# A change to a kernel

A Trainium2 kernel in raw Bass. Each change is traced through the code before it is run; then its result is given, and at the end why.

## The inputs

From the reference program:

~~~python
D_MODEL = 1024
BATCH = 1
SEQ = 512
DEPTH = 1
D_RNN = 1280
N_RNN_BLOCKS = 10
RNN_BLOCK = D_RNN // N_RNN_BLOCKS
RNN_CONV_WIDTH = 4
LRU_C = 8.0
N_HEADS = 8
HEAD_DIM = 128
D_ATTN = N_HEADS * HEAD_DIM
Q_BLOCK = 128
D_FF = 3 * D_MODEL
FFN_CONV_WIDTH = 3
RMS_EPS = 1e-6
SPLIT_SIZES = (D_RNN, D_RNN, D_ATTN, D_ATTN, D_ATTN, N_HEADS, 2 * D_MODEL)
D_IN = sum(SPLIT_SIZES)
N_MOD = 6
kernel_name = "hybrid_rglru_fox_convffn_adaln"
_drawn_inputs = setup_inputs
def setup_inputs(seed: int = 0) -> dict:
    key = jax.random.key(seed)
    ks = iter(jax.random.split(key, 40))
    nrm = lambda shape, s: jax.random.normal(next(ks), shape, jnp.float32) * s
    L = DEPTH
    a0 = jax.random.uniform(next(ks), (L, D_RNN), jnp.float32, 0.9, 0.999)
    return {
        "x": nrm((BATCH, SEQ, D_MODEL), 1.0),
        "c": nrm((BATCH, D_MODEL), 1.0),
        "w_ada": nrm((L, D_MODEL, N_MOD * D_MODEL), D_MODEL ** -0.5),
        "b_ada": nrm((L, N_MOD * D_MODEL), 0.01),
        "g_norm1": 1.0 + nrm((L, D_MODEL), 0.02),
        "w_in": nrm((L, D_MODEL, D_IN), D_MODEL ** -0.5),
        "w_rnn_conv": nrm((L, RNN_CONV_WIDTH, D_RNN), RNN_CONV_WIDTH ** -0.5),
        "b_rnn_conv": nrm((L, D_RNN), 0.01),
        "w_lru_a": nrm((L, N_RNN_BLOCKS, RNN_BLOCK, RNN_BLOCK), RNN_BLOCK ** -0.5),
        "b_lru_a": nrm((L, D_RNN), 0.01),
        "w_lru_i": nrm((L, N_RNN_BLOCKS, RNN_BLOCK, RNN_BLOCK), RNN_BLOCK ** -0.5),
        "b_lru_i": nrm((L, D_RNN), 0.01),
        "lru_lambda": jnp.log(a0) - jnp.log1p(-a0),
        "b_fgate": 3.0 + nrm((L, N_HEADS), 0.1),
        "w_proj_rnn": nrm((L, D_RNN, D_MODEL), D_RNN ** -0.5),
        "w_proj_attn": nrm((L, D_ATTN, D_MODEL), D_ATTN ** -0.5),
        "w_out": nrm((L, D_MODEL, D_MODEL), D_MODEL ** -0.5),
        "g_norm2": 1.0 + nrm((L, D_MODEL), 0.02),
        "w_ffn_up": nrm((L, D_MODEL, 2 * D_FF), D_MODEL ** -0.5),
        "w_ffn_conv": nrm((L, FFN_CONV_WIDTH, D_FF), FFN_CONV_WIDTH ** -0.5),
        "b_ffn_conv": nrm((L, D_FF), 0.01),
        "w_ffn_down": nrm((L, D_FF, D_MODEL), D_FF ** -0.5),
        "w_ada_final": nrm((D_MODEL, 2 * D_MODEL), D_MODEL ** -0.5),
        "b_ada_final": nrm((2 * D_MODEL,), 0.01),
        "g_final": 1.0 + nrm((D_MODEL,), 0.02),
    }
def setup_inputs(seed=0):
    import zlib
    import numpy as np
    out = dict(_drawn_inputs(seed))
    spreads = {}
    factors = {'b_ada': 3.691,
     'g_norm1': 5.088,
     'b_rnn_conv': 8.0,
     'b_lru_a': 35.389,
     'b_lru_i': 31.582,
     'b_fgate': 64.0,
     'g_norm2': 4.952,
     'b_ffn_conv': 37.322,
     'b_ada_final': 5.46,
     'g_final': 9.714}
    for name, (base, spread) in spreads.items():
        noise = np.random.default_rng([zlib.crc32(name.encode()), seed]).standard_normal(out[name].shape)
        drawn = base * np.exp(spread * noise) if base else spread * noise
        out[name] = __import__('jax').numpy.asarray(drawn.astype(out[name].dtype))
    for name, factor in factors.items():
        out[name] = (out[name] * factor).astype(out[name].dtype)
    return out
~~~

## The kernel

This version passes the check below. Parts that the changes do not touch are left out, as marked.

~~~python
import concourse.bass as bass
from concourse import mybir
from contextlib import ExitStack
FP32 = mybir.dt.float32
F32R = mybir.dt.float32r
BF16 = mybir.dt.bfloat16
ACT = mybir.ActivationFunctionType
ALU = mybir.AluOpType
AX_X = mybir.AxisListType.X
ds = bass.ds
P = 128
T = 512
NB = T // P
D = 1024
KD = D // P
DR = 1280
NR = DR // P
H = 8
DFF = 3 * D
NF = DFF // P
# ... lines 21 to 40 left out
V_BADA = 0
V_G1 = V_BADA + 5 * KD
V_CW = V_G1 + KD
V_ROWS_A = V_CW + 4 * NR
V_CB = V_ROWS_A
V_BA, V_BI, V_LAM = V_CB + NR, V_CB + 2 * NR, V_CB + 3 * NR
# ... lines 47 to 49 left out
V_FB = V_FW + 3 * NF
V_END = V_FB + NF
M_SH1, M_SC1, M_GT1, M_SH2, M_SC2 = (KD * v for v in range(5))
N_COLS, N_START = 10, 4
def hybrid_block(nc, x, c, w_ada, b_ada, g_norm1, w_in, w_rnn_conv, b_rnn_conv, w_lru_a, b_lru_a,
# ... lines 55 to 58 left out
    with ctx:
        def sem(name):
            return ctx.enter_context(nc.semaphore(name))
# ... lines 62 to 64 left out
        def at(name, kb, shape, dtype=FP32):
            return nc.alloc_sbuf_tensor_at(name, shape, dtype, offset=base + int(kb * KB))
        HI, LO = 0, 1
# ... lines 68 to 90 left out
        wsplit_r0 = at("wsplit_r0", 96, [P, 2, 2048], F32R)
        wraw_r0 = at("wraw_r0", 184, [P, 2048])
# ... lines 93 to 106 stand in the diff
        prob = at("prob", 178, [P, 2, 1280])
        nFb = at("nFb", 188, [P, 2, T])
        mt = at("mt", 180, [P, 2, T])
        xn = at("xn", 178, [P, 2, D])
        htmp2 = at("htmp2", 186, [P, 2, T])
        g1row = at("g1row", 194, [P, D])
# ... lines 113 to 118 left out
        bc = at("bc", 178, [P, 3, D])
        g_rows = at("g_rows", 190, [P, D])
        o_nat = at("o_nat", 80, [P, NB, D])
        x2 = at("x2", 96, [P, NB, D])
# ... lines 123 to 125 left out
        vrows = at("vrows", 192, [P, 3, P])
        ident = at("ident", 200, [P, P])
# ... lines 128 to 133 stand in the diff
        fl1 = at("fl1", 203.5, [P, NB, H])
        fl2 = at("fl2", 203.75, [P, NB, H])
# ... lines 136 to 147 left out
        sp_m8, sp_p4 = cols(106, NR), cols(116, NR)
        ss3 = cols(136, 2 * NB)
# ... lines 150 to 161 stand in the diff
        w_pr_v = w_proj_rnn[0].rearrange("(k p) n -> p k n", p=P)
        w_pa_v = w_proj_attn[0].rearrange("(k p) n -> p k n", p=P)
# ... lines 164 to 178 left out
        ada_first_loaded = [sem(f"ada_first_loaded{n}") for n in range(2 * N_START)]
# ... lines 180 to 182 left out
        g1_loaded = sem("g1_loaded")
# ... lines 184 to 186 left out
        bc_loaded = sem("bc_loaded")
# ... lines 188 to 196 left out
        consts = sem("consts")
# ... lines 198 to 210 left out
        gs_done = sem("gs_done")
        h_tmp = sem("h_tmp")
# ... lines 213 to 221 stand in the diff
        fw_lo = sem("fw_lo")
        fl_mm = sem("fl_mm")
# ... lines 224 to 262 left out
        ya_lo = sem("ya_lo")
# ... lines 264 to 267 left out
        bc_done = sem("bc_done")
# ... lines 269 to 310 left out
        def wait_from(eng, s, value):
            if not isinstance(value, int) or value > 0:
                eng.wait_ge(s, value)
# ... lines 314 to 316 left out
        S_AT = [(2, 0), (4, 0), (2, P), (3, 0)]
# ... lines 318 to 321 left out
        PT_AT = {0: (5, 0, 0), 1: (6, 0, 4 * P), 3: (6, 3 * P, 7 * P), 2: (4, 2 * P, 8 * P)}
# ... lines 323 to 333 left out
        def _(sp):
            def load(c0, i, src, k, n, stride=2):
                s = c0 % 2
                sp.wait_ge(w_lo, c0 + 1 + stride * i)
                sp.dma_start(wraw[:, s, 0:k * n].rearrange("p (k n) -> p k n", k=k), src)\
                  .then_inc(w_loaded[s], 16)
            def load_ada(idx, src, raw=(ada_raw[:, 0], ada_raw[:, 1])):
                for s in range(2):
# ... lines 342 to 349 stand in the diff
                g, v, q = n // 4, n // 2 % 2, n % 2
                if n >= 6:
                    sp.wait_ge(ada_mm, 1)
                sp.dma_start(ada_first[:, n % 6],
                             cols_of(w_ada_v, (D if v == 0 else 0) + T * g, T)[:, 4 * q:4 * q + 4, :])\
                  .then_inc(ada_first_loaded[n], 16)
            def load_half(raw, col, half, loaded):
                sp.dma_start(raw[:, 1024 * half:1024 * half + 1024].rearrange("p (k n) -> p k n", k=4),
                             cols_of(w_in_v, col, 256)[:, 4 * half:4 * half + 4, :]).then_inc(loaded, 16)
            sp.dma_start(ccol, c[0].rearrange("(k p) -> p k", p=P), allow_slow_non_contiguous=True)\
              .then_inc(c_loaded, 16)
            for b in range(NB):
                sp.dma_start(x_nat[:, b], x_v[:, b]).then_inc(x_loaded[b], 16)
            def rows(a, r0, src, n):
                sp.dma_start(vrows[r0:r0 + n, a], src).then_inc(vec_loaded, 16)
# ... lines 365 to 384 left out
            def load_lru(blocks):
                sp.dma_start(lru_raw[:, 0], w_la_v[:, blocks, :]).then_inc(lru_loaded, 16)
                sp.dma_start(lru_raw[:, 1], w_li_v[:, blocks, :]).then_inc(lru_loaded, 16)
            sp.wait_ge(ada_mm, 2)
            load_lru(ds(0, 2))
            load(C_RNN + 1, 1, cols_of(w_in_v, COL_GR + 256, 256), KD, 256)
            sp.wait_ge(lru_lo, 2)
            load_lru(ds(2, 2))
            with sp.Fori(2, NR // 2) as i:
                load(C_RNN, i, cols_of(w_in_v, COL_XR + 256 * i, 256), KD, 256)
                load(C_RNN + 1, i, cols_of(w_in_v, COL_GR + 256 * i, 256), KD, 256)
                sp.wait_ge(lru_lo, 1 + i)
# ... lines 397 to 404 left out
            load(C_MIX + 14, 0, cols_of(w_pr_v, 6 * P, P), NR, P)
            load(C_MIX + 15, 0, cols_of(w_pr_v, 7 * P, P), NR, P)
            load_ada2(4)
            def load_nF(i4):
                row = nF_dram.rearrange("(a h) t -> a (h t)", a=1)[:, ds(i4 * (T // 2), 2 * T)]
                sp.dma_start(nFb[:, :, :].rearrange("p h t -> p (h t)"), row.broadcast_to([P, 2 * T]))\
                  .then_inc(nF_loaded, 16)
# ... lines 412 to 418 stand in the diff
                if i4 == 4:
                    sp.wait_ge(fl_step, 7)
                    sp.dma_start(nF_dram, nF[:, :]).then_inc(nF_stored, 16)
                    sp.wait_ge(nF_stored, 16)
                    load_nF(0)
                load(C_ATT, i4, cols_of(w_in_v, COL_Q + 64 * i4, 256), KD, 256, 1)
                load(C_ATT + 1, i4, cols_of(w_in_v, COL_K + 64 * i4, 256), KD, 256, 1)
                load(C_ATT + 2, i4, cols_of(w_in_v, COL_V + 64 * i4, 256), KD, 256, 1)
                sp.wait_ge(s_add, 2 * i4)
                load_nF(i4)
            for i in range(1, H // 2):
                load_step(4 * i)
# ... lines 431 to 438 stand in the diff
            for half in range(2):
                sp.dma_start(wraw_o[:, half].rearrange("p (k n) -> p k n", k=4),
                             w_out_v[:, 4:8, T * half:T * half + T]).then_inc(wo_loaded[half], 16)
            sp.wait_ge(w_used, whole(C_PRA + 3))
            sp.dma_start(x1_nat[:, :, :], x_v).then_inc(xr_loaded, 16)
            def load_up(i):
                load(C_UP, i, cols_of(w_up_v, 256 * i, 256), KD, 256)
                load(C_UP + 1, i, cols_of(w_up_v, DFF + 256 * i, 256), KD, 256)
            load_up(0)
            for idx in range(10, 12):
                load_up(idx - 9)
                load_ada(idx, cols_of(w_ada_v, T * idx, T))
# ... lines 451 to 457 stand in the diff
                load(C_DOWN, i, rows_of[:, 0:2], 2, D)
                load(C_DOWN + 1, i, rows_of[:, 2:4], 2, D)
            load(C_END - 2, 0, w_dn_v[:, NF - 8:NF - 6, :], 2, D)
            sp.wait_ge(act_lo, 8)
            for n in range(2):
                u0 = NF - 4 + 2 * n
                sp.dma_start(wraw_x[:, n].rearrange("p (k n) -> p k n", k=2), w_dn_v[:, u0:u0 + 2, :])\
                  .then_inc(wx_loaded[n], 16)
            load(C_END - 1, 0, w_dn_v[:, NF - 6:NF - 4, :], 2, D)
            for b in range(NB):
                for half in range(2):
                    sp.wait_ge(o_done, 2 * b + half + 1)
                    cs = slice(T * half, T * half + T)
                    sp.dma_start(out_v[:, b, cs], o_nat[:, b, cs]).then_inc(out_stored, 16)
            sp.wait_ge(out_stored, 16 * 2 * NB)
        @block.gpsimd
        def _(pool):
            pool.memset(ident[:, :], 0.0).then_inc(consts, 1)
            pool.memset(maskf[:, :], 0.0).then_inc(consts, 1)
            pool.wait_ge(consts, 2)
            pool.affine_select(out=ident[:, :], in_=ident[:, :], compare_op=ALU.not_equal, fill=1.0,
                               base=0, pattern=[[-1, P]], channel_multiplier=1).then_inc(consts, 1)
            pool.affine_select(out=maskf[:, :], in_=maskf[:, :], compare_op=ALU.is_ge, fill=MASKED,
                               base=0, pattern=[[-1, P]], channel_multiplier=1).then_inc(consts, 1)
            pool.memset(ones[:, :], 1.0).then_inc(consts, 1)
            pool.memset(onesrow[:, :], 1.0).then_inc(consts, 1)
            pool.wait_ge(consts, 5)
            pool.tensor_copy(ones_r[:, :], ones[:, :]).then_inc(consts, 1)
        @block.scalar
        def _(ae):
# ... lines 488 to 525 left out
            def h_high(k):
                ae.wait_ge(gs_done, 1 + k // 4)
                wait_from(ae, h_lo, k - 1)
                ae.activation(htmp[:, k % 2], xT_out[:, k], ACT.Identity, scale=gs1[:, k:k + 1],
                              bias=mod[:, M_SH1 + k:M_SH1 + k + 1]).then_inc(h_tmp, 1)
# ... lines 531 to 545 left out
            def conv_first(i, t):
# ... lines 547 to 553 left out
                col = t + 2 * i
                ae.activation(xc[i % 2][:, t], ps[:, t if i else 4 + t, :], ACT.Identity,
                              scale=vec[:, V_CW + 3 * NR + col:V_CW + 3 * NR + col + 1],
                              bias=vec[:, V_CB + col:V_CB + col + 1]).then_inc(conv0, 1)
# ... lines 558 to 563 left out
            def sigmoids(i):
# ... lines 565 to 568 left out
                for t in range(2):
                    ae.activation(ig[i % 2][:, t], ps[:, 6 + t, :], ACT.Sigmoid,
                                  bias=vec[:, V_BI + t + 2 * i:V_BI + t + 2 * i + 1]).then_inc(sig_done, 1)
                for t in range(2):
                    ae.activation(rg[:, t], ps[:, 4 + t, :], ACT.Sigmoid,
                                  bias=vec[:, V_BA + t + 2 * i:V_BA + t + 2 * i + 1]).then_inc(sig_done, 1)
# ... lines 575 to 778 left out
            for b in range(1, NB):
                x1_squares(b)
# ... lines 781 to 791 stand in the diff
                ae.wait_ge(w_used, c0 + 1 + 2 * i)
# ... lines 793 to 798 left out
            def up_step(i, following, weights=True):
                if weights:
                    hi(C_UP + 1, i)
                for t in range(2):
# ... lines 803 to 807 left out
                    ae.activation(cv[:, t], ps[:, t, :], ACT.Identity,
                                  scale=vec[:, ds(V_FW + 2 * NF + t + 2 * i, 1)],
                                  bias=vec[:, ds(V_FB + t + 2 * i, 1)]).then_inc(fconv0, 1)
# ... lines 811 to 840 left out
        def _(ve):
            F = FP32
# ... lines 843 to 847 left out
            def ada_first_sums(g, v, some=None):
                acc = (ada_acc, ada_acc2)[v]
                ks = ADA_DVE[g, v]
                before = ada_summed(g, v)
                for n, k in enumerate(ks):
# ... lines 853 to 858 left out
                    if n == 0:
                        if g:
                            ve.wait_ge(ada_mm, v + 1)
                        ve.tensor_scalar(acc[:, :], w, cact[:, k:k + 1], None, ALU.mult).then_inc(ada_part, 1)
# ... lines 863 to 866 left out
            def ada_first_store(g, between=None):
                a, b = 4 * g, 4 * g + 4
                ve.wait_ge(ada_mm, 2 * g + 1)
                ve.scalar_tensor_tensor(gs1[:, a:b], ps[:, 7, a:b], 1.0, vec[:, V_BADA + KD + a:V_BADA + KD + b],
                                        ALU.add, ALU.add).then_inc(ada_out, 1)
                ve.wait_ge(ada_out, 2 * g + 1)
                ve.tensor_tensor(gs1[:, a:b], gs1[:, a:b], vec[:, V_G1 + a:V_G1 + b], ALU.mult).then_inc(ada_sum, 1)
                if between:
                    between()
                ve.wait_ge(ada_mm, 2 * g + 2)
                ve.tensor_tensor(mod[:, M_SH1 + a:M_SH1 + b], ps[:, 6, a:b],
                                 vec[:, V_BADA + a:V_BADA + b], ALU.add).then_inc(ada_out, 1)
                ve.wait_ge(ada_sum, g + 1)
                ve.wait_ge(ada_out, 2 * g + 2)
                ve.sem_inc(gs_done, 1)
            def ada_some(idx, k0, k1, raw, acc):
                before = 8 * (idx - N_START) + ADA_FIRST
                for k in range(k0, k1):
                    w = raw[k // 4][:, k % 4]
# ... lines 886 to 931 stand in the diff
                  .then_inc(mean, 1)
                ve.wait_ge(summed, 2 * b + 2)
                ve.wait_ge(mean, 2 * b + 1)
                ve.scalar_tensor_tensor(m[:, b:b + 1], ss[:, 2 * b + 1:2 * b + 2], 1.0 / D, m[:, b:b + 1],
                                        ALU.mult, ALU.add).then_inc(mean, 1)
            def rsqrt_block(r, m, b, mean, rooted, done):
# ... lines 938 to 947 left out
                ve.scalar_tensor_tensor(rb, t, 1.5, rb, ALU.add, ALU.mult).then_inc(done, 1)
# ... lines 949 to 961 left out
            ve.sem_inc(lru_lo, 1)
# ... lines 963 to 968 stand in the diff
            ve.wait_ge(ms1_sum, NB)
            ve.tensor_scalar(ss1, ss1, 1.0 / D, EPS, ALU.mult, ALU.add).then_inc(ms1_mean, 1)
# ... lines 971 to 1038 left out
            def conv(i, t):
                ve.wait_ge(conv0, 2 * i + t + 1)
                xt = xc[i % 2][:, t]
                for d in range(1, 4):
                    if d > 1:
                        ve.wait_ge(conv_tap, 6 * i + 3 * t + d - 1)
                    col = V_CW + (3 - d) * NR + t + 2 * i
# ... lines 1046 to 1183 left out
            def scores_add(i, t):
# ... lines 1185 to 1189 left out
                for turn, qb in enumerate(S_ORDER):
                    n = P * (qb + 1)
                    bank, a = S_AT[qb]
# ... lines 1193 to 1195 left out
                    if qb:
                        ve.scalar_tensor_tensor(pr[:, 0:n - P], ps[:, bank, a:a + n - P], nfq, nFb[:, t, 0:n - P],
                                                ALU.subtract, ALU.add).then_inc(s_below, 1)
                    if turn == 0:
                        ve.wait_ge(nf_masked, 2 * (i - 1) + t + 1)
                    ve.scalar_tensor_tensor(pr[:, n - P:n], ps[:, bank, a + n - P:a + n], nfq, nFm[t][:, qb],
                                            ALU.subtract, ALU.add).then_inc(s_add, 1)
# ... lines 1203 to 1205 left out
                    ve.tensor_reduce(nmx[:, t, qb:qb + 1], pr, AX_X, ALU.max, negate=True).then_inc(s_max, 1)
# ... lines 1207 to 1213 left out
            def probs_lo(i, t):
                for g, (bank, a, n, to) in enumerate(PT_EVAC):
                    ve.wait_ge(pt_hi, 6 * (i - 1) + 3 * t + g + 1)
                    ve.tensor_tensor(pt[:, LO, to:to + n], ps[:, bank, a:a + n],
                                     pt[:, HI, to:to + n].bitcast(F), ALU.subtract).then_inc(pt_lo, 1)
            def y_lo(i, t):
                ve.wait_ge(ya_hi, 2 * (i - 1) + t + 1)
                ve.tensor_tensor(yatt[:, LO, 2 * (i - 1) + t], ps[:, 7, :],
                                 yatt[:, HI, 2 * (i - 1) + t].bitcast(F), ALU.subtract).then_inc(ya_lo, 1)
            def att_step(i, sums=True):
                a, b = 2 * i + 4, 2 * i + 5
                scores_add(i, 0)
                lo(C_ATT, i, stride=4)
# ... lines 1227 to 1236 stand in the diff
                y_lo(i, 0)
                probs_lo(i, 1)
                if sums:
# ... lines 1240 to 1243 left out
                if sums:
                    ada2(a, 4, 7)
# ... lines 1246 to 1261 stand in the diff
            v_first_lo(0)
            ada2(4, 4, 7)
# ... lines 1264 to 1266 left out
              .then_inc(fl_step, 1)
            ada2(4, 7, 8)
# ... lines 1269 to 1275 stand in the diff
            lo(C_ATT + 2)
            qk_lo(0, 0, 0)
# ... lines 1278 to 1280 left out
            ve.wait_ge(consts, 6)
            ve.tensor_tensor_scan(nF[:, :], onesrow[:, :], ps[0:H, 3, :], 0.0, ALU.mult, ALU.add)\
              .then_inc(fl_step, 1)
            lo(C_ATT + 3)
            qk_lo(0, 0, 1)
            ve.wait_ge(nFq_mm, 1)
# ... lines 1287 to 1295 stand in the diff
            att_step(H // 2 - 1, sums=False)
            last = H // 2
# ... lines 1298 to 1307 left out
            def gate_out(half):
                ve.wait_ge(w_loaded[half], landed(C_OUT + half))
                w = wraw[:, half].rearrange("p (k n) -> p k n", k=4)
                row = g1row[:, T * half:T * half + T].rearrange("p (a n) -> p a n", a=1)
                ve.tensor_tensor(w, w, row.broadcast_to([P, 4, T]), ALU.mult).then_inc(o_gated, 1)
            def gate_out_x(half):
                ve.wait_ge(wo_loaded[half], 16)
                w = wraw_o[:, half].rearrange("p (k n) -> p k n", k=4)
                row = g1row[:, T * half:T * half + T].rearrange("p (a n) -> p a n", a=1)
                ve.tensor_tensor(w, w, row.broadcast_to([P, 4, T]), ALU.mult).then_inc(ox_gated, 1)
            def out_lo_x(half):
                ve.wait_ge(ox_hi, half + 1)
                ve.tensor_tensor(wsplit_o[:, half, LO], wraw_o[:, half], wsplit_o[:, half, HI].bitcast(F),
                                 ALU.subtract).then_inc(ox_lo, 1)
            for cc in range(4):
# ... lines 1323 to 1329 stand in the diff
                for t in range(2):
                    jt = 2 * cc + t
                    wait_from(ve, mb_lo, jt - 1)
                    if t == 0:
                        ve.wait_ge(tile0, first(C_PRA + cc))
                    else:
                        ve.wait_ge(w_used, whole(C_PRA + cc))
                    ve.wait_ge(siga_done, jt + 1)
                    ve.tensor_tensor(mt[:, t], ps[:, 2 * (cc % 2) + t, :], sig_a[:, jt], ALU.mult)\
                      .then_inc(mb_mul, 1)
                    ve.wait_ge(mb_mul, jt + 1)
                    ve.tensor_tensor(mt[:, t], mt[:, t], merged_a[:, jt], ALU.add).then_inc(mb_add, 1)
                for t in range(2):
                    jt = 2 * cc + t
# ... lines 1344 to 1349 stand in the diff
            lo(C_OUT + 1)
            gate_out_x(1)
# ... lines 1352 to 1355 left out
            def x1_block(b, between=None):
                for half in range(2):
# ... lines 1358 to 1361 left out
                    ve.tensor_tensor(x1_nat[:, b, cs], ps[:, n, :], x1_nat[:, b, cs], ALU.add).then_inc(x1_done, 1)
# ... lines 1363 to 1395 left out
            def down_lo_x(n):
# ... lines 1397 to 1399 left out
                for u in range(2):
                    ve.wait_ge(actx_hi, 2 * n + u + 1)
                    ve.tensor_tensor(act_x[:, 2 * n + u, LO], act[:, NF - 4 + 2 * n + u],
                                     act_x[:, 2 * n + u, HI].bitcast(F), ALU.subtract).then_inc(actx_lo, 1)
            def down_lo(c0, i=0):
                lo(c0, i)
                for u in range(2):
# ... lines 1407 to 1409 left out
                    ve.tensor_tensor(act_s[:, sl, LO], act[:, n + 4 * i], act_s[:, sl, HI].bitcast(F),
                                     ALU.subtract).then_inc(act_lo, 1)
            def up_step(i, following, idx=None, weights=True):
                if weights:
                    lo(C_UP + 1, i)
                for t in range(2):
# ... lines 1416 to 1418 left out
                    for d in range(1, 3):
                        if d > 1:
                            ve.wait_ge(fconv_tap, 4 * i + 2 * t + d - 1)
                        ve.scalar_tensor_tensor(cv[:, t, d:T], ps[:, t, 0:T - d],
                                                vec[:, ds(V_FW + (2 - d) * NF + t + 2 * i, 1)],
                                                cv[:, t, d:T], ALU.mult, ALU.add).then_inc(fconv_tap, 1)
                following(i)
                for t in range(2):
                    ve.wait_ge(fgelu, 2 * i + t + 1)
                    if t == 0:
                        ve.wait_ge(tile0, first(C_UP + 1, i))
                    else:
# ... lines 1431 to 1446 stand in the diff
            up_step(NF // 2 - 1, first_down)
            gate_down(C_DOWN + 1)
            with ve.Fori(0, N_DOWN // 2 - 1) as i:
# ... lines 1450 to 1458 left out
            ve.wait_ge(bc_done, 1)
            for b in range(NB):
                for half in range(2):
                    n, cs = 2 * b + half, slice(T * half, T * half + T)
                    ve.wait_ge(down_mm, n + 1)
                    ve.tensor_tensor(x2[:, b, cs], ps[:, n, :], x1_nat[:, b, cs], ALU.add).then_inc(x2_add, 1)
                    ve.wait_ge(x2_add, n + 1)
                    ve.tensor_tensor(o_nat[:, b, cs], x2[:, b, cs], bc[:, 2, cs], ALU.mult).then_inc(x2_gain, 1)
                mean_block(ms3, ss3, b, ms3_sum, ms3_mean)
                rsqrt_block(rs3, ms3, b, ms3_mean, ms3_sqrt, rs3_done)
                for half in range(2):
                    cs = slice(T * half, T * half + T)
                    ve.wait_ge(x2_gain, 2 * b + half + 1)
                    ve.scalar_tensor_tensor(o_nat[:, b, cs], o_nat[:, b, cs], rs3[:, b:b + 1], bc[:, 1, cs],
                                            ALU.mult, ALU.add).then_inc(o_done, 1)
        @block.tensor
        def _(te):
# ... lines 1476 to 1489 left out
            def project2(split, x_, bank, k0, k1, ready):
                for k in range(k0, k1):
                    ready(k)
                    for t in range(2):
                        ins = mm3(ps[:, bank + t, :],
                                  lambda part: split[:, part, k * 256 + P * t:k * 256 + P * t + P], features(x_, k),
# ... lines 1496 to 1506 stand in the diff
                if g:
                    te.wait_ge(ada_out, v + 1)
# ... lines 1509 to 1512 left out
            def ada_first_total(g, v):
# ... lines 1514 to 1518 left out
                ins.then_inc(ada_mm, 1)
# ... lines 1520 to 1523 left out
            te.wait_ge(consts, 7)
# ... lines 1525 to 1665 left out
            def scores(i, t):
# ... lines 1667 to 1671 left out
                for qb in S_ORDER:
                    n = P * (qb + 1)
                    bank, a = S_AT[qb]
                    mm3(ps[:, bank, a:a + n], lambda part: qk[:, t, 0, part, P * qb:P * qb + P],
                        lambda part: qk[:, t, 1, part, 0:n], True, True).then_inc(s_mm, 1)
            def prob_transposes(i, t):
                te.wait_ge(p_norm, 8 * (i - 1) + 4 * t + 4)
                for kbs in ((0,), (1, 3), (2,)):
                    if kbs == (2,) and t == 0:
                        te.wait_ge(s_add, 8 * (i - 1) + 8)
                    for kb in kbs:
                        bank, a, _ = PT_AT[kb]
                        for qb in range(kb, NB):
                            at_ = a + P * (qb - kb)
                            pcol = P_AT[qb] + P * kb
                            ins = te.transpose(ps[:, bank, at_:at_ + P], prob[:, t, pcol:pcol + P], ident[:, :])
# ... lines 1688 to 1695 stand in the diff
                    n = T - P * kb
# ... lines 1697 to 1699 left out
                ins.then_inc(pv_mm, 1)
# ... lines 1701 to 1707 stand in the diff
                te.wait_ge(siga_done, 2 * (i - 1) + 1)
# ... lines 1709 to 1714 left out
                te.wait_ge(att_lo, 6 * i + 1)
# ... lines 1716 to 1724 stand in the diff
            qk_proj(0, 0, 0)
# ... lines 1726 to 1728 left out
            for b in range(NB):
                ins = te.transpose(ps[0:H, 3, P * b:P * b + P], fl1[:, b], ident[:, :])
# ... lines 1731 to 1734 left out
            for b in range(NB):
                ins = te.transpose(ps[:, 2, H * b:H * b + H], nF[:, P * b:P * b + P], ident[0:H, 0:H])
# ... lines 1737 to 1743 stand in the diff
            att_step(H // 2 - 1, sums=False)
# ... lines 1745 to 1749 left out
            def pra_first(k0, k1, t):
                for k in range(k0, k1):
                    te.wait_ge(ya_lo, k + 1)
# ... lines 1753 to 1767 left out
            for cc in range(1, 4):
                te.wait_ge(w_lo, whole(C_PRA + cc))
                for t in range(2):
                    jt = 2 * cc + t
                    if cc == 1:
                        te.wait_ge(s_add, 4 * H)
# ... lines 1774 to 1781 stand in the diff
                    for k in range(4):
# ... lines 1783 to 1833 left out
            for c0, bank in ((C_UP, 0), (C_UP + 1, 2)):
                for t in range(2):
# ... lines 1836 to 1842 stand in the diff
                return mm3(ps[:, 2 * b + half, :], lambda part: act_s[:, 2 * s + u, part, P * b:P * b + P],
                           lambda part: wsplit[:, s, part, D * u + T * half:D * u + T * half + T], start, stop)
            def down_chunk(c0, i=0, start=False):
                te.wait_ge(w_lo, whole(c0, i))
                te.wait_ge(act_lo, 2 * (c0 - C_DOWN) + 2 + 4 * i)
# ... lines 1848 to 1854 stand in the diff
                            ins = down_half(c0 % 2, u, b, half, start and u == 0, False)
# ... lines 1856 to 1858 left out
            with te.Fori(1, N_DOWN // 2 - 1) as i:
# ... lines 1860 to 1866 left out
            te.wait_ge(act_lo, NF - 4)
# ... lines 1868 to 1895 left out
~~~

## The check

Each version is built for the chip and then run in the instruction-level simulator with its race detector on. The run must end, and the outputs must be finite and agree with the reference within bounds. A version can fail by a data race, a semaphore race, a deadlock, NaN or inf, wrong values, a read of memory that it has not written, or a refusal by the build. The simulator fills memory that was never written with NaN and refuses most reads of bytes that still belong to an earlier tile.

## Change 1, to the kernel above

~~~diff
--- before.py
+++ after.py
@@ -93,14 +93,15 @@
         ada_first = at("ada_first", 128, [P, 6, 4, T])
         ada_raw = at("ada_raw", 160, [P, 2, 4, T])
         ada_acc = at("ada_acc", 176, [P, T])
-        ada_split = at("ada_split", 194, [P, 2, T], F32R)
+        ada_turned = at("ada_turned", 194, [P, T])
+        ada_sums = at("ada_sums", 196, [P, 6, 16])
+        ada_bias = at("ada_bias", 196.5, [96, 32])
         ada_acc2 = at("ada_acc2", 178, [P, T])
         htmp = at("htmp", 180, [P, 2, T])
         merged_a = at("merged_a", 144, [P, KD, T])
         ada2_acc = at("ada2_acc", 104, [P, T])
-        ada2_diag = at("ada2_diag", 106, [P, T])
-        ada2_diag_last = at("ada2_diag_last", 124, [P, T])
-        ada2_split = at("ada2_split", 108, [P, 2, T], F32R)
+        ada2_turned = at("ada2_turned", 108, [P, T])
+        ada2_sums = at("ada2_sums", 110, [P, 6, 16])
         ada2_raw = [at("ada2_raw0", 120, [P, 4, T]), at("ada2_raw1", 136, [P, 4, T])]
         pt = at("pt", 160, [P, 2, 1280], F32R)
         vh = at("vh", 170, [P, 2, NB, 2 * P], F32R)
@@ -128,6 +129,7 @@
         ones = at("ones", 200.5, [P, P])
         maskf = at("maskf", 201, [P, P])
         vec = at("vec", 201.5, [P, V_END])
+        mod_rows = at("mod_rows", 202.5, [2 * KD, P])
         mod = at("mod", 203, [P, 5 * KD])
         fw = at("fw", 203.25, [P, KD, H])
         vw = [at("vw_hi", 160, [P, KD, 256 + H], F32R), at("vw_lo", 178, [P, KD, 256 + H], F32R)]
@@ -150,12 +152,16 @@
         ss2 = cols(144, 2 * NB)
         newton_t = cols(126, NB)
         mhalf = cols(130, NB)
+        fold = at("fold", 204.875, [P, 32])
+        ada2_bias = at("ada2_bias", 205, [96, 32])
         nmx = at("nmx", 205.125, [P, 2, NB])
         psum_row = at("psum_row", 205.25, [P, 2, NB])
         rsum = at("rsum", 205.375, [P, 2, NB])
         ones_r = at("ones_r", 205.5, [P, P], F32R)
         ps = ctx.enter_context(nc.psum_tensor("ps", [P, 8, T], FP32))
         nF_dram = nc.dram_tensor("nF_dram", [H, T], FP32).ap()
+        mod2_dram = nc.dram_tensor("mod2_dram", [3 * D], FP32).ap()
+        mod3_dram = nc.dram_tensor("mod3_dram", [3 * D], FP32).ap()
         w_in_v = w_in[0].rearrange("(k p) n -> p k n", p=P)
         w_ada_v = w_ada[0].rearrange("(k p) n -> p k n", p=P)
         w_adf_v = w_ada_final.rearrange("(k p) n -> p k n", p=P)
@@ -213,9 +219,15 @@
         h_hi = sem("h_hi")
         h_lo = sem("h_lo")
         ada_part = sem("ada_part")
-        ada_hl = sem("ada_hl")
+        ada_turn = sem("ada_turn")
+        ada_folded = sem("ada_folded")
+        fold_done = sem("fold_done")
+        bias_loaded = sem("bias_loaded")
+        mod_stored = sem("mod_stored")
+        mod_rows_loaded = sem("mod_rows_loaded")
+        mod_rows_mm = sem("mod_rows_mm")
+        mod_done = sem("mod_done")
         ada_mm = sem("ada_mm")
-        ada_pick = sem("ada_pick")
         ada_sum = sem("ada_sum")
         ada_out = sem("ada_out")
         fw_hi = sem("fw_hi")
@@ -342,8 +354,7 @@
                     sp.wait_ge(ada_part, 8 * (idx - N_START) + ADA_FIRST + 4 * s - 4)
                     sp.dma_start(raw[s], src[:, 4 * s:4 * s + 4, :]).then_inc(ada_loaded[s], 16)
             def load_ada2(n):
-                col = 4 if n == 4 else 5 if n == N_COLS - 1 else n + 1
-                load_ada(n, cols_of(w_ada_v, T * col, T), (ada2_raw[0][:, :, :], ada2_raw[1][:, :, :]))
+                load_ada(n, cols_of(w_ada_v, T * n, T), (ada2_raw[0][:, :, :], ada2_raw[1][:, :, :]))
             def cols_of(v, col, n):
                 return v[:, :, ds(col, n)]
             def load_first(n):
@@ -412,7 +423,8 @@
             load(C_ATT, 0, cols_of(w_in_v, COL_V, 256), KD, 256)
             load(C_ATT + 1, 0, cols_of(w_in_v, COL_Q, 256), KD, 256)
             load(C_ATT + 2, 0, cols_of(w_in_v, COL_K, 256), KD, 256)
-            sp.dma_start(g1row[:, :], b_ada[:, 2 * D:3 * D].broadcast_to([P, D])).then_inc(g1_loaded, 16)
+            sp.dma_start(ada2_bias[:, :], b_ada[0, 2 * D:5 * D].rearrange("(q j) -> q j", j=32))\
+              .then_inc(bias_loaded, 16)
             def load_step(i4):
                 load(C_ATT - 1, i4, cols_of(w_in_v, COL_MA - 256 + 64 * i4, 256), KD, 256, 1)
                 load_ada2(i4 // 2 + 3)
@@ -431,8 +443,18 @@
                 if i < H // 2 - 1:
                     load_ada2(2 * i + 4)
             load(C_PRA - 1, 0, cols_of(w_in_v, COL_MA + 768, 256), KD, 256)
-            for cc in range(4):
+            def load_pra(cc):
                 load(C_PRA + cc, 0, cols_of(w_pa_v, 256 * cc, 256), KD, 256)
+            sp.wait_ge(ada_out, 5)
+            sp.dma_start(mod2_dram.rearrange("(q j) -> q j", j=32), ada2_bias[:, :]).then_inc(mod_stored, 16)
+            load_pra(0)
+            sp.wait_ge(mod_stored, 16)
+            sp.dma_start(mod_rows[:, :], mod2_dram[D:3 * D].rearrange("(q j) -> q j", j=P))\
+              .then_inc(mod_rows_loaded, 16)
+            sp.dma_start(g1row[:, :], mod2_dram[0:D].rearrange("(a n) -> a n", a=1).broadcast_to([P, D]))\
+              .then_inc(g1_loaded, 16)
+            for cc in range(1, 4):
+                load_pra(cc)
             for half in range(2):
                 load(C_OUT + half, 0, w_out_v[:, 0:4, T * half:T * half + T], 4, T)
             sp.wait_ge(pv_mm, H)
@@ -451,7 +473,15 @@
             with sp.Fori(3, 7) as i:
                 load_up(i)
                 load_ada(9 + i, cols_of(w_adf_v, T * i - 3 * T, T))
-            with sp.Fori(7, NF // 2) as i:
+            load_up(7)
+            load_up(8)
+            sp.wait_ge(ada_out, 6)
+            sp.dma_start(mod3_dram.rearrange("(q j) -> q j", j=32), ada_bias[:, :]).then_inc(mod_stored, 16)
+            load_up(9)
+            sp.wait_ge(mod_stored, 32)
+            sp.dma_start(bc[:, :, :].rearrange("p v d -> p (v d)"),
+                         mod3_dram.rearrange("(a n) -> a n", a=1).broadcast_to([P, 3 * D])).then_inc(bc_loaded, 16)
+            with sp.Fori(10, NF // 2) as i:
                 load_up(i)
             with sp.Fori(0, N_DOWN // 2 - 1) as i:
                 rows_of = w_dn_v[:, ds(4 * i, 4), :]
@@ -781,11 +811,11 @@
                 h2_high(b - 1)
             h2_high(NB - 1)
             ae.wait_ge(h2_lo, 2 * NB)
-            for dst, src in ((bc[:, 0], b_ada[:, 5 * D:6 * D]),
-                             (bc[:, 1:3].rearrange("p v d -> p (v d)"),
-                              b_ada_final.rearrange("(a n) -> a n", a=1)),
-                             (g_rows[:, :], g_final.rearrange("(a n) -> a n", a=1))):
-                ae.dma_start(dst, src.broadcast_to([P, src.shape[1]])).then_inc(bc_loaded, 16)
+            ae.dma_start(ada_bias[0:32, :], b_ada[0, 5 * D:6 * D].rearrange("(q j) -> q j", j=32))\
+              .then_inc(bias_loaded, 16)
+            ae.dma_start(ada_bias[32:96, :], b_ada_final.rearrange("(q j) -> q j", j=32)).then_inc(bias_loaded, 16)
+            ae.dma_start(g_rows[:, :], g_final.rearrange("(a n) -> a n", a=1).broadcast_to([P, D]))\
+              .then_inc(bias_loaded, 16)
             def down_hi(c0, i=0):
                 s = c0 % 2
                 ae.wait_ge(w_gated, c0 - C_DOWN + 1 + 2 * i)
@@ -886,46 +916,31 @@
                     if k % 4 == 0:
                         ve.wait_ge(ada_loaded[k // 4], 16 * (idx - N_START) + 16)
                     if k == 0:
-                        wait_from(ve, ada_hl, 2 * (idx - N_START))
+                        wait_from(ve, ada_turn, idx - N_START)
                         ve.tensor_scalar(acc[:, :], w, cact[:, k:k + 1], None, ALU.mult).then_inc(ada_part, 1)
                     else:
                         ve.wait_ge(ada_part, before + k)
                         ve.scalar_tensor_tensor(acc[:, :], w, cact[:, k:k + 1], acc[:, :], ALU.mult, ALU.add)\
                           .then_inc(ada_part, 1)
-            def ada_halves(idx, acc, split):
-                ve.wait_ge(ada_mm, idx)
+            def ada_fold(idx, acc, turned, sums, slot):
                 ve.wait_ge(ada_part, 8 * (idx - N_START) + ADA_FIRST + 8)
-                ve.tensor_copy(split[:, HI], acc[:, :]).then_inc(ada_hl, 1)
-                ve.wait_ge(ada_hl, 2 * (idx - N_START) + 1)
-                ve.tensor_tensor(split[:, LO], acc[:, :], split[:, HI].bitcast(F), ALU.subtract)\
-                  .then_inc(ada_hl, 1)
+                wait_from(ve, ada_folded, idx - N_START)
+                ve.transpose(turned[:, :], acc[:, :]).then_inc(ada_turn, 1)
+                ve.wait_ge(ada_turn, idx - N_START + 1)
+                ve.tensor_reduce(sums[:, ds(slot, 1), :].rearrange("p a b -> p (a b)"),
+                                 turned[:, :].rearrange("p (b j) -> p b j", j=32), AX_X, ALU.add)\
+                  .then_inc(ada_folded, 1)
             def ada(idx):
                 ada_some(idx, 0, 8, (ada_raw[:, 0], ada_raw[:, 1]), ada_acc)
-                ada_halves(idx, ada_acc, ada_split)
+                ada_fold(idx, ada_acc, ada_turned, ada_sums, idx - N_COLS)
             def ada2(idx, k0, k1):
                 ada_some(idx, k0, k1, ada2_raw, ada2_acc)
-            def ada2_halves(idx):
-                ada_halves(idx, ada2_acc, ada2_split)
-            def ada_store(n, bank, picked, col):
-                ve.wait_ge(ada_mm, n + 1)
-                ve.tensor_tensor(picked[:, :].rearrange("p (j n) -> p j n", j=4),
-                                 ps[:, bank, :].rearrange("p (j n) -> p j n", j=4),
-                                 ident[:, :].rearrange("p (a n) -> p a n", a=1).broadcast_to([P, 4, P]),
-                                 ALU.mult).then_inc(ada_pick, 1)
-                ve.wait_ge(ada_pick, n - N_START)
-                m = mod[:, ds(4 * col, 4)]
-                ve.tensor_reduce(m, picked[:, :].rearrange("p (j n) -> p j n", j=4), AX_X, ALU.add)\
-                  .then_inc(ada_sum, 1)
-                ve.wait_ge(ada_sum, n - N_START + 2)
-                ve.tensor_tensor(m, m, vec[:, ds(V_BADA + 4 * col, 4)], ALU.add).then_inc(ada_out, 1)
-            def gate1_store(n, half):
-                ve.wait_ge(ada_mm, n + 1)
-                row = g1row[:, T * half:T * half + T]
-                ve.tensor_tensor(row, ps[:, 7, :], row, ALU.add).then_inc(ada_out, 1)
-            def ada_store_row(idx):
-                ve.wait_ge(ada_mm, idx + 1)
-                row = bc[:, :, :].rearrange("p v d -> p (v d)")[:, ds(T * idx - T * N_COLS, T)]
-                ve.tensor_tensor(row, ps[:, 6, :], row, ALU.add).then_inc(ada_out, 1)
+            def ada2_fold(idx):
+                ada_fold(idx, ada2_acc, ada2_turned, ada2_sums, idx - N_START)
+            def ada_biased(n, bank, bias, loaded):
+                ve.wait_ge(ada_mm, n)
+                ve.wait_ge(bias_loaded, loaded)
+                ve.tensor_tensor(bias[:, :], ps[0:96, bank, 0:32], bias[:, :], ALU.add).then_inc(ada_out, 1)
             def mean_block(m, ss, b, summed, mean):
                 ve.wait_ge(summed, 2 * b + 1)
                 ve.tensor_scalar(m[:, b:b + 1], ss[:, 2 * b:2 * b + 1], 1.0 / D, EPS, ALU.mult, ALU.add)\
@@ -963,6 +978,9 @@
             ve.wait_ge(csig_done, 1)
             ve.tensor_tensor(cact, ccol, csig, ALU.mult).then_inc(cact_done, 1)
             ve.wait_ge(cact_done, 1)
+            ve.wait_ge(consts, 3)
+            ve.tensor_reduce(fold[:, :], ident[:, :].rearrange("p (a j) -> p j a", j=32), AX_X, ALU.add)\
+              .then_inc(fold_done, 1)
             ve.wait_ge(vec_mm, 1)
             ve.tensor_copy(vec[:, 0:V_ROWS_A], ps[:, 0, 0:V_ROWS_A]).then_inc(vec_ok, 1)
             lam = vec[:, V_LAM:V_LAM + NR]
@@ -1227,10 +1245,8 @@
                 probs_norm(i, 0)
                 scores_add(i, 1)
                 probs_norm(i, 1)
-                if sums:
-                    ada_store(a - 1, 7, ada2_diag, a)
-                else:
-                    gate1_store(a - 1, 1)
+                if not sums:
+                    ada_biased(5, 7, ada2_bias, 16)
                 probs_lo(i, 0)
                 lo(C_ATT + 1, i, stride=4)
                 qk_lo(i, 0, 0)
@@ -1246,16 +1262,14 @@
                 qk_lo(i, 0, 1)
                 if sums:
                     ada2(a, 7, 8)
-                    ada2_halves(a)
+                    ada2_fold(a)
                     ada2(b, 0, 3)
                 qk_lo(i, 1, 1)
                 lo(C_ATT + 3, i, stride=4)
-                if sums:
-                    ada_store(a, 7, ada2_diag, a + 1)
                 v_lo(i, 0)
                 if sums:
                     ada2(b, 3, 8)
-                    ada2_halves(b)
+                    ada2_fold(b)
                 v_lo(i, 1)
             lo(C_ATT + 1)
             ada2(4, 0, 4)
@@ -1269,7 +1283,7 @@
             ve.wait_ge(fl_act, 1)
             ve.tensor_scalar(fl2[:, :, :], fl2[:, :, :], 1.0, None, ALU.add).then_inc(fl_step, 1)
             ve.tensor_scalar(fl1[:, :, :], fl1[:, :, :], 0.0, None, ALU.min).then_inc(fl_step, 1)
-            ada2_halves(4)
+            ada2_fold(4)
             ve.wait_ge(fl_act, 2)
             ve.wait_ge(fl_step, 5)
             ve.tensor_tensor(fl1[:, :, :], fl2[:, :, :], fl1[:, :, :], ALU.subtract).then_inc(fl_step, 1)
@@ -1287,9 +1301,7 @@
             ve.tensor_copy(nFq[:, :, :].rearrange("p b h -> p (b h)"), ps[:, 2, 0:NB * H]).then_inc(fl_step, 1)
             ve.wait_ge(fl_step, 8)
             ada2(5, 3, 8)
-            ve.wait_ge(g1_loaded, 16)
-            gate1_store(4, 0)
-            ada2_halves(5)
+            ada2_fold(5)
             qk_lo(0, 1, 1)
             with ve.Fori(1, H // 2 - 1) as i:
                 att_step(i)
@@ -1323,7 +1335,9 @@
                 if cc:
                     lo(C_PRA + 1 + cc)
                 if cc == 2:
-                    ve.wait_ge(ada_out, N_COLS)
+                    ve.wait_ge(mod_rows_mm, 1)
+                    ve.tensor_copy(mod[:, M_SH2:M_SH2 + 2 * KD], ps[:, 4, 0:2 * KD]).then_inc(mod_done, 1)
+                    ve.wait_ge(g1_loaded, 16)
                     gate_out(0)
                 if cc == 3:
                     gate_out(1)
@@ -1344,6 +1358,7 @@
                     ve.wait_ge(mb_hi, jt + 1)
                     ve.tensor_tensor(h[:, LO, jt], mt[:, t], h[:, HI, jt].bitcast(F), ALU.subtract)\
                       .then_inc(mb_lo, 1)
+            ve.wait_ge(mod_done, 1)
             ve.scalar_tensor_tensor(gs2, mod[:, M_SC2:M_SC2 + KD], 1.0, vec[:, V_G2:V_G2 + KD],
                                     ALU.add, ALU.mult).then_inc(gs_done, 1)
             gate_out_x(0)
@@ -1431,16 +1446,15 @@
                         ve.wait_ge(w_used, whole(C_UP + 1, i))
                     ve.tensor_tensor(act[:, 2 * i + t], gg[:, t], ps[:, 2 + t, :], ALU.mult)\
                       .then_inc(act_done, 1)
-                if idx is not None:
-                    ada_store_row(idx)
             up_step(0, lambda i: lo(C_UP + 2, i), weights=False)
-            ve.wait_ge(bc_loaded, 48)
             with ve.Fori(1, 7) as i:
                 up_step(i, lambda i: lo(C_UP + 2, i), 9 + i)
-            ve.wait_ge(ada_out, 16)
-            ve.scalar_tensor_tensor(bc[:, 2], bc[:, 2], 1.0, g_rows[:, :], ALU.add, ALU.mult).then_inc(bc_done, 1)
+            ada_biased(6, 6, ada_bias, 48)
             with ve.Fori(7, NF // 2 - 1) as i:
                 up_step(i, lambda i: lo(C_UP + 2, i))
+            ve.wait_ge(bc_loaded, 16)
+            ve.wait_ge(bias_loaded, 64)
+            ve.scalar_tensor_tensor(bc[:, 2], bc[:, 2], 1.0, g_rows[:, :], ALU.add, ALU.mult).then_inc(bc_done, 1)
             def first_down(i):
                 gate_down(C_DOWN)
                 down_lo(C_DOWN)
@@ -1496,11 +1510,11 @@
                                   k == 0, k == KD - 1)
                         if k == KD - 1:
                             ins.then_inc(tile0 if t == 0 else w_used, 1)
-            def ada_total(idx, bank=6, split=ada_split):
-                te.wait_ge(ada_hl, 2 * (idx - N_START) + 2)
-                te.wait_ge(ada_out, idx)
-                te.matmul(ps[:, bank, :], ones_r[:, :], split[:, LO], start=True, stop=False)
-                te.matmul(ps[:, bank, :], ones_r[:, :], split[:, HI], start=False, stop=True).then_inc(ada_mm, 1)
+            def ada_totals(n, bank, sums):
+                te.wait_ge(fold_done, 1)
+                te.wait_ge(ada_folded, 6 * n)
+                te.matmul(ps[0:96, bank, 0:32], sums[:, :, :].rearrange("p n b -> p (n b)"), fold[:, :],
+                          start=True, stop=True).then_inc(ada_mm, 1)
             def ada_piece(g, v, k, begin=False):
                 q = 4 * g + 2 * v + k // 4
                 te.wait_ge(ada_first_loaded[q], 16)
@@ -1688,8 +1702,8 @@
                     ins.then_inc(t_mm, 1)
             def weighted(i, t):
                 te.wait_ge(pt_lo, 6 * (i - 1) + 3 * t + 3)
-                if t == 0:
-                    te.wait_ge(ada_out, min(2 * i + 4, 10) if isinstance(i, int) else 2 * i + 4)
+                if t == 0 and isinstance(i, int):
+                    te.wait_ge(ada_out, 5)
                 if t == 1:
                     te.wait_ge(ya_lo, 2 * (i - 1) + 1)
                 for kb in range(NB):
@@ -1701,7 +1715,9 @@
             def att_step(i, sums=True):
                 scores(i, 0)
                 gate_proj(i, 0)
-                ada_total(2 * i + 3, 7, ada2_split)
+                if not sums:
+                    te.wait_ge(ya_lo, 2 * (i - 1))
+                    ada_totals(1, 7, ada2_sums)
                 scores(i, 1)
                 gate_proj(i, 1)
                 prob_transposes(i, 0)
@@ -1716,9 +1732,6 @@
                 qk_proj(i, 1, 0)
                 te.wait_ge(att_lo, 6 * i + 2)
                 qk_proj(i, 1, 1)
-                if sums:
-                    te.wait_ge(ya_lo, 2 * i)
-                    ada_total(2 * i + 4, 7, ada2_split)
                 v_proj(i)
             te.wait_ge(mixa_done, KD - 1)
             v_first()
@@ -1737,7 +1750,6 @@
             ins.then_inc(nFq_mm, 1)
             te.wait_ge(att_lo, 4)
             qk_proj(0, 1, 1)
-            ada_total(4, 7, ada2_split)
             te.wait_ge(att_lo, 5)
             with te.Fori(1, H // 2 - 1) as i:
                 att_step(i)
@@ -1774,8 +1786,13 @@
                     else:
                         te.wait_ge(mb_mul, jt - 3)
                     project(C_PRA + cc, yatt, 2 * (cc % 2) + t, t).then_inc(tile0 if t == 0 else w_used, 1)
+                if cc == 1:
+                    te.wait_ge(mod_rows_loaded, 16)
+                    te.transpose(ps[:, 4, 0:2 * KD], mod_rows[:, :], ident[0:2 * KD, 0:2 * KD])\
+                      .then_inc(mod_rows_mm, 1)
             def out_chunk(half):
                 te.wait_ge(w_lo, whole(C_OUT + half))
+                te.wait_ge(mod_done, 1)
                 for b in (2, 3, 0, 1):
                     if b < 2:
                         te.wait_ge(mb_mul, 2 * b + half + 5)
@@ -1836,7 +1853,7 @@
                     up_half(c0, bank + t, t, 256).then_inc(tile0 if t == 0 else w_used, 1)
             with te.Fori(1, 7) as i:
                 up_step(i)
-                ada_total(9 + i)
+            ada_totals(2, 6, ada_sums)
             with te.Fori(7, NF // 2) as i:
                 up_step(i)
             def down_half(s, u, b, half, start, stop):
@@ -1848,7 +1865,7 @@
                 for u in range(2):
                     for b in (2, 3, 0, 1):
                         if start and u == 0 and b == 2:
-                            te.wait_ge(ada_out, 16)
+                            te.wait_ge(ada_out, 6)
                         if start and u == 0 and b == 0:
                             te.wait_ge(act_done, NF)
                         for half in range(2):
~~~

### Trace

1. Hunks in order.
- Buffers: `ada_turned` 194, `ada_sums` 196, `ada_bias` 196.5, `ada2_turned` 108, `ada2_sums` 110 replace the splits and diags. `mod_rows` 202.5, `fold` 204.875, `ada2_bias` 205 and two DRAM scratch tensors are new.
- Semaphores: `ada_turn`, `ada_folded`, `fold_done`, `bias_loaded`, `mod_*` are new; `ada_hl`, `ada_pick` are gone.
- SP: `load_ada2` takes column n. `ada2_bias` loads early; `mod2_dram` is stored and read back into `mod_rows`, `g1row`; `mod3_dram` is stored and read back into `bc`.
- ACT queue: two DMAs into `ada_bias` and one into `g_rows`, all on `bias_loaded`.
- DVE: `ada_fold`, `ada_biased`, the `fold` reduce, the `mod` copy, moved `bc_done`.
- PE: `ada_totals` into banks 7 and 6, a transpose into bank 4, changed waits in `weighted` and `out_chunk`.

2. Space. `ada_turned` takes 2 KiB (194–196), `ada_sums` 6·16·4 = 384 B, and `ada_bias` 128 B from 196.5; all lie inside the old 4 KiB split. `ada2_turned` and `ada2_sums` end at 110.375, inside 108–112. `mod_rows` has 512 B, 202.5–203, ending where `mod` starts. `vec` starts at 201.5; with `V_LAM` = 118 and `V_FB` = `V_FW` + 72, `V_END` is about 232 columns (928 B), ending near 202.41. `fold` and `ada2_bias` fill 204.875–205.125 and `nmx` starts there. The base of `cols` is in left-out lines, so the lower edge of `fold` is not decided here.

3. Is the sum over partitions right? The Trainium skill's VectorE page says the DVE transpose works in independent 32×32 blocks. So `turned[32a+r, 32b+j] = acc[32a+j, 32b+r]`, and the reduce over j gives `sums[32a+r, slot, b]`. `fold[p, j]` is 1 where p mod 32 = j. The matmul output row 16·slot+b, column j, is the total of column 32b+j of that chunk, which is element 32m+j of the 3072. This matches `"(q j) -> q j", j=32`. Stationary is [128, 96], moving [128, 32], output 96 partitions in one bank. The values agree.

4. Slots and counts. `ada2_fold` runs with 4, 5, then 6, 7 (i=1) and 8, 9 (i=2): slots 0–5, `ada_folded` = 6. `load_ada2(n)` reads columns 512·4 to 512·10 = 2D to 5D, and `ada2_bias` has the same range. The FFN loop passes idx 10–15, slots 0–5, `ada_folded` = 12. The call sites of `ada` are left out. `ada_mm` is 4 after the first sums, then 5 and 6; `ada_out` follows with 5 and 6. The new constants agree.

5. Overwrites of the accumulators. `wait_from(ve, ada_turn, idx - N_START)` precedes the first write of `acc`, and `ada_folded` precedes the next write of `turned`. Both closed.

6. Is `fold` computed from a finished `ident`? `ve.wait_ge(consts, 3)`: Pool's printed increments are ident memset 1, mask memset 2, ident select 3, then mask select, ones, onesrow, and `ones_r` as the 7th. The third is the select on one engine's queue, and PE waits for `fold_done`. The existing `pool.wait_ge(consts, 5)` with a sixth increment behind it has the same form on an engine with an in-order queue, unlike a DMA stream.

7. Bank 7 in attention. For loop values of i, `weighted(i, 0)` loses its `ada_out` wait. Can it overwrite bank 7 while `y_lo` of the step before reads it? It waits `pt_lo, 6*(i-1)+3`; for i=2 that is 9, and those increments come from `probs_lo(2, 0)`, after the earlier `y_lo` in DVE's strict FIFO; `y_lo` itself waits for ACT's `ya_hi`. At i=3, `ada_totals(1, 7, ...)` waits `ya_lo` 4, and `weighted(3, 0)` waits `ada_out` 5. DVE reaches `ada_biased(5, ...)` after `scores_add(3, 1)`, whose scores PE issues after the totals. No cycle.

8. `mod2_dram`. SP waits `ada_out` 5, stores, then waits `mod_stored` 16 before the two reads, which have separate semaphores. `mod_rows_loaded` 16 precedes the PE transpose [16, 128] into bank 4, columns 0–15. DVE copies into `mod[:, 24:40]` after `mod_rows_mm`, and `out_chunk` waits `mod_done`. `gate_out(0)` waits `g1_loaded` 16. DVE's cc=2 needs PE's cc=1, and SP needs `ada_out` 5 and the `w_lo` of `load_pra(0)`, neither from DVE's cc loop. Closed.

9. `mod3_dram`. SP stops at `ada_out` 6 after `load_up(8)`. That load needs chunks freed by `up_step(7)`, which follows `ada_biased(6, ...)` on DVE; the latter needs PE's totals after `up_step(6)`, for which `load_up(7)` was issued already. `mod_stored` 32 precedes the `bc` read, and `bc_loaded` 16 precedes its use. No cycle.

10. `bias_loaded`. Its increments are:
- SP, `ada2_bias`: 16, already waited for at 16 in the last attention step.
- ACT, `ada_bias[0:32, :]`: 16.
- ACT, `ada_bias[32:96, :]`: 16.
- ACT, `g_rows`: 16.

The three ACT DMAs are issued back to back with nothing between them. DVE then does `ada_biased(6, 6, ada_bias, 48)`, that is `ve.wait_ge(bias_loaded, 48)`, and reads all 96 rows of `ada_bias`. The total goes to 64, so 48 is an intermediate value. Must it be the two `ada_bias` loads that supply 32 of it?

11. The Trainium skill's DMA page says that completion is not FIFO per issuing engine, and that with two DMAs in flight on one semaphore a lower count may be filled by the later one's early engine completions. Here 16 (SP) + 16 (`g_rows`) + 16 (one half of `ada_bias`) also makes 48, as do partial counts from the three. Any other ordering would have to come from a separate wait: DVE's preceding waits in the printed code, such as those on `ada_mm`, `fgelu`, tiles and weights, do not test these DMAs. The DMAs start well before the wait, after `h2_lo`, so the bytes would normally be there; that is timing and not order. The removed code put three DMAs on `bc_loaded` and waited for 48 of 48, the full sum. The final `ve.wait_ge(bias_loaded, 64)` is likewise a full sum, but comes after the read.

12. Remaining places. `g1row` shares 194–198 with `ada_turned`, `ada_sums` and `ada_bias`; its readers are DVE gates before the `out_lo_x` chain and `h2_lo`, so ACT's loads come later. PE's first down chunk waits `ada_out` 6 for bank 6. Both closed.

13. Weighing. The arithmetic, counts, banks and round trips through DRAM hold. The one open fault is the wait for 48 on `bias_loaded` while three unordered DMAs raise it to 64: different increments can meet it. The consequent read of `ada_bias` is unordered too, but the root and the first thing to report is the ambiguous wait. It is present on every schedule as code, though a checker that treats one queue's DMAs as ordered would miss it. Forecast: failure as a semaphore race.

Verdict before the run: it fails with a semaphore race (chance of passing: 13 in 100).

### Result

The version failed with a semaphore race.

~~~text
SemaphoreRace: DVE (I-2932) waits for semaphore $163 bias_loaded >= 48, which can be met by Activation (I-1201) (incremented it to 32), Activation (I-1202) (incremented it to 48) and also by Activation (I-1202) (incremented it to 48), Activation (I-1203) (incremented it to 64): on hardware the wait may pass after either.
~~~

## Trying a fix

Steps 10 and 11 found this fault: I-1201, I-1202 and I-1203 are the three Activation DMAs, and I-1203, the `g_rows` load, lifts `bias_loaded` to 64 unordered with DVE's wait for 48. That load needs another semaphore; `bc_loaded` serves, waited for only at its full sum.

~~~diff
--- before.py
+++ after.py
@@ -816,5 +816,5 @@
             ae.dma_start(ada_bias[32:96, :], b_ada_final.rearrange("(q j) -> q j", j=32)).then_inc(bias_loaded, 16)
             ae.dma_start(g_rows[:, :], g_final.rearrange("(a n) -> a n", a=1).broadcast_to([P, D]))\
-              .then_inc(bias_loaded, 16)
+              .then_inc(bc_loaded, 16)
             def down_hi(c0, i=0):
                 s = c0 % 2
@@ -1453,6 +1453,5 @@
             with ve.Fori(7, NF // 2 - 1) as i:
                 up_step(i, lambda i: lo(C_UP + 2, i))
-            ve.wait_ge(bc_loaded, 16)
-            ve.wait_ge(bias_loaded, 64)
+            ve.wait_ge(bc_loaded, 32)
             ve.scalar_tensor_tensor(bc[:, 2], bc[:, 2], 1.0, g_rows[:, :], ALU.add, ALU.mult).then_inc(bc_done, 1)
             def first_down(i):
~~~

`bias_loaded` ends at 16 + 16 + 16 = 48, so its wait needs every increment. `bc_loaded` gets 16 from the `g_rows` load and 16 from the `bc` load, and the single wait for 32 needs both, in whichever order they land. The earlier wait for 16 on `bias_loaded` precedes the Activation DMAs through `h2_lo`. No semaphore and no space is added. The remaining risk is a later fault, such as one over the bytes of `bc`, whose earlier readers stand partly in left-out lines. Chance of passing: 87 in 100.

The patched version passed the check.

The patch cures the fault: the check passed with 48 and 32 as full sums, though the patched version was not run on a chip. It gives up no overlap and keeps the change; `g_rows` returns to `bc_loaded`, and its bytes are needed only at `bc_done`. The forecast's order through `h2_lo` rests on left-out lines: `ae.wait_ge(h2_lo, 2 * NB)` is printed, but not who raises it. No other printed place needs mending.

## Why change 1 failed

The deciding rule stands on the DMA page of the Trainium skill: completion is not FIFO per issuing engine, and a later DMA's early engine completions can fill a lower count. Before the change the three broadcast loads were on `bc_loaded`, and DVE waited for all 48.

On a chip the wait may pass before some rows of `ada_bias` have landed, and the add would then use old bytes. The loads are issued well ahead, so this is rare, but no wait excludes it; not run.

The trace in hindsight. The forecast was right, and steps 10 and 11 decided it. The message also settles the doubt left in step 13, whether a checker might treat one queue's DMAs as ordered: for the increments of these DMAs on one semaphore it does not.

The counts that hold on a recount are those of step 4: slots 0 to 5, `ada_folded` 6 and 12, `ada_mm` and `ada_out` 5 and 6; step 3's 96 rows of 32 hold too.

Step 2 left the base of `cols` and so the lower edge of `fold` to left-out lines, and step 4 the call sites of `ada`. The patch touches neither, and the patched version passed.

To carry over. When a change puts several DMAs on one semaphore, add up every increment that can have been issued by each wait, landed or in flight: a wait below that sum does not say which transfers have landed, even when one queue issued them in order, unless every increment that it does not count is ordered after the wait or after the increments that it counts.
